# A change to a kernel

A Trainium2 kernel in raw Bass. Each change is traced through the code before it is run; then its result is given, and at the end why.

## The inputs

From the reference program:

~~~python
D_MODEL = 2048
BATCH = 1
SEQ = 256
DEPTH = 2
GLA_H = 4
GLA_DK = 64
GLA_DV = 128
GLA_GATE_RANK = 16
GLA_GATE_TAU = 16.0
GLA_CHUNK = 16
SSD_DINNER = 512
SSD_HD = 64
SSD_H = SSD_DINNER // SSD_HD
SSD_G = 2
SSD_N = 128
SSD_CONV = 4
SSD_CONV_DIM = SSD_DINNER + 2 * SSD_G * SSD_N
SSD_CHUNK = 64
MLA_H = 4
MLA_NOPE = 128
MLA_ROPE = 64
MLA_QK = MLA_NOPE + MLA_ROPE
MLA_V = 128
MLA_Q_LORA = 384
MLA_KV_LORA = 128
DIL_H = 4
DIL_HD = 128
DIL_CONFIGS = ((128, 1), (512, 4), (2048, 16))
DIL_MAX_W = 2048
Q_BLOCK = 128
ROPE_THETA = 10000.0
EPS = 1e-6
D_MIX = GLA_H * GLA_DV + SSD_DINNER + MLA_H * MLA_V + DIL_H * DIL_HD
IN_WIDTHS = (GLA_H * GLA_DV, SSD_DINNER, MLA_H * MLA_V, DIL_H * DIL_HD,
             GLA_H * GLA_DK, GLA_H * GLA_DK, GLA_H * GLA_DV, GLA_GATE_RANK,
             SSD_CONV_DIM, SSD_H,
             MLA_Q_LORA, MLA_KV_LORA, MLA_ROPE,
             DIL_H * DIL_HD, DIL_H * DIL_HD, DIL_H * DIL_HD)
N_IN = sum(IN_WIDTHS)
def setup_inputs(seed: int = 0) -> dict:
    key = jax.random.key(seed)
    ks = jax.random.split(key, 24)
    def nrm(k, shape, scale):
        return jax.random.normal(k, shape, jnp.float32) * scale
    def gain(k, n):
        return 1.0 + nrm(k, (DEPTH, n), 0.02)
    x = nrm(ks[0], (BATCH, SEQ, D_MODEL), 1.0)
    offs = jax.random.randint(ks[1], (BATCH, 1), 0, SEQ, dtype=jnp.int32)
    positions = offs + jnp.arange(SEQ, dtype=jnp.int32)[None, :]
    dt0 = jnp.exp(jax.random.uniform(ks[2], (DEPTH, SSD_H), jnp.float32, math.log(1e-3), math.log(1e-1)))
    return {
        'x': x,
        'positions': positions,
        'ln_g': gain(ks[3], D_MODEL),
        'w_in': nrm(ks[4], (DEPTH, D_MODEL, N_IN), D_MODEL ** -0.5),
        'w_out': nrm(ks[5], (DEPTH, D_MIX, D_MODEL), D_MIX ** -0.5),
        'gla_gate_w2': nrm(ks[6], (DEPTH, GLA_GATE_RANK, GLA_H * GLA_DK), GLA_GATE_RANK ** -0.5),
        'gla_gate_b': nrm(ks[7], (DEPTH, GLA_H * GLA_DK), 0.1),
        'gla_norm_g': gain(ks[8], GLA_DV),
        'ssd_conv_w': nrm(ks[9], (DEPTH, SSD_CONV, SSD_CONV_DIM), SSD_CONV ** -0.5),
        'ssd_conv_b': nrm(ks[10], (DEPTH, SSD_CONV_DIM), 0.02),
        'ssd_dt_bias': dt0 + jnp.log(-jnp.expm1(-dt0)),
        'ssd_A_log': jnp.log(jax.random.uniform(ks[11], (DEPTH, SSD_H), jnp.float32, 1.0, 16.0)),
        'ssd_D': 1.0 + nrm(ks[12], (DEPTH, SSD_H), 0.1),
        'ssd_norm_g': gain(ks[13], SSD_DINNER),
        'mla_q_norm_g': gain(ks[14], MLA_Q_LORA),
        'mla_kv_norm_g': gain(ks[15], MLA_KV_LORA),
        'mla_w_uq': nrm(ks[16], (DEPTH, MLA_Q_LORA, MLA_H * MLA_QK), MLA_Q_LORA ** -0.5),
        'mla_w_ukv': nrm(ks[17], (DEPTH, MLA_KV_LORA, MLA_H * (MLA_NOPE + MLA_V)), MLA_KV_LORA ** -0.5),
        'mla_q_head_g': gain(ks[18], MLA_QK),
        'mla_k_head_g': gain(ks[19], MLA_QK),
        'dil_q_g': gain(ks[20], DIL_HD),
        'dil_k_g': gain(ks[21], DIL_HD),
    }
def setup_inputs(seed=0):
    import zlib
    import numpy as np
    out = dict(_drawn_inputs(seed))
    spreads = {}
    factors = {'gla_gate_b': 3.525,
     'gla_norm_g': 7.82,
     'ssd_conv_b': 3.194,
     'ssd_norm_g': 4.186,
     'mla_q_norm_g': 8.0,
     'mla_kv_norm_g': 8.0,
     'mla_q_head_g': 8.0,
     'mla_k_head_g': 8.0,
     'dil_q_g': 8.0,
     'dil_k_g': 8.0}
    for name, (base, spread) in spreads.items():
        noise = np.random.default_rng([zlib.crc32(name.encode()), seed]).standard_normal(out[name].shape)
        drawn = base * np.exp(spread * noise) if base else spread * noise
        out[name] = jnp.asarray(drawn.astype(out[name].dtype))
    for name, factor in factors.items():
        out[name] = (out[name] * factor).astype(out[name].dtype)
    return out
~~~

## The kernel

This version passes the check below. Parts that the changes do not touch are left out, as marked.

~~~python
from contextlib import ExitStack
import numpy as np
import concourse.bass as bass
from concourse import mybir
ALU = mybir.AluOpType
ACT = mybir.ActivationFunctionType
AX = mybir.AxisListType
F32 = mybir.dt.float32
F32R = mybir.dt.float32r
U8 = mybir.dt.uint8
I32 = mybir.dt.int32
P = 128
S, D, DEPTH = 256, 2048, 2
T = S // P
KT = D // P
# ... lines 16 to 25 left out
N_GATE = 2048
CONV_W = DEPTH * KT
CONV_B = CONV_W + DEPTH * SSD_TAPS * SSD_CT
ROWS = CONV_B + DEPTH * SSD_CT
# ... lines 30 to 39 left out
WB = 512
NARROW = 278
BLOCKS = [("u", N_GATE + c, WB) for c in (0, 1024, 512, 1536, 2048, 2560)]
BLOCKS += [("u", N_GATE + 3072 + i * NARROW, NARROW) for i in range(4)]
# ... lines 44 to 46 left out
for _g in GATE_ORDER:
    GATE_BLOCK[len(BLOCKS)] = _g
    BLOCKS.append(("gate", _g * WB, WB))
N_INB = len(BLOCKS)
OUT_BLOCK = {}
for _c in range(D // WB):
    OUT_BLOCK[len(BLOCKS)] = _c
    BLOCKS.append(("out", _c * WB, WB))
UK = 2
UPB = KT // UK
UNITS = len(BLOCKS) * UPB
U_OUT = N_INB * UPB
RAW, SPLIT = 4, 4
assert UNITS % RAW == 0 and UNITS % SPLIT == 0
# ... lines 61 to 112 left out
X_NEXT = {UNITS - 6: 0, UNITS - 4: 1}
EVAC_AT = {(b + 1) * UPB + 2: b for b in range(N_INB)}
ORDER = {"pe": [], "act": [], "dve": [], "pool": []}
COUNTING = [True]
def build(nc, x_d, pos_d, ln_g, w_in, w_out, gla_w2, gla_b, gla_ng, conv_w, conv_b, dt_bias, A_log, D_d, ssd_ng,
          q_ng, kv_ng, w_uq, w_ukv, q_hg, k_hg, dq_g, dk_g, consts_d, masks_d, out_d):
    ctx = ExitStack()
    with ctx:
        def sb(name, shape, dt=F32):
            return ctx.enter_context(nc.sbuf_tensor(name, shape, dt))
        def sem(name):
            return ctx.enter_context(nc.semaphore(name))
        x = sb("x", [P, T, D])
        raw = sb("raw", [P, RAW, UK, WB])
        w_hi = sb("w_hi", [P, SPLIT, UK, WB], F32R)
        w_lo = sb("w_lo", [P, SPLIT, UK, WB], F32R)
# ... lines 129 to 131 left out
        o = sb("o", [P, 4, T, WB])
# ... lines 133 to 195 left out
        mv = u[:, :, 1536:2048]
        msq = A(6168, 1536, "p (t h d) -> p t h d", t=T, h=4)
        mtmp = [A(i * 512, 512, "p (t h d) -> p t h d", t=T, h=8) for i in range(4)]
        mqT, mkT = two(A(0, 1024), 4), two(A(1024, 1024), 4)
        mrT = A(2048, 1024, "p (a b s) -> p a b s", a=2, b=2)
        mrr = A(2048, 1024, "p (t h d) -> p t h d", t=T, h=8)
        Pb, PT = two(A(4096, 768), 2), two(A(4864, 768), 2)
        cT = two(A(3072, 1024), 4)
        gate = two(A(3072, 1024), 2)
        dqk = u[:, :, COL["dq"]:COL["dq"] + 1024].rearrange("p t (h d) -> p t h d", h=8)
        dv = u[:, :, COL["dv"]:COL["dv"] + 512]
        dsq = A(5632, 1024, "p (t h d) -> p t h d", t=T, h=4)
        dtmp = [A(5632 + i * 512, 512, "p (t h d) -> p t h d", t=T, h=4) for i in range(4)]
        dqT, dkT = two(A(5632, 1024), 4), two(A(6656, 1024), 4)
        def stat(a, n):
            return st[:, a:a + n]
        xss, xrs = stat(0, 2), stat(2, 2)
        gss, grs = stat(4, 8), stat(12, 8)
        dtv, dta, las, gcol, eA, dts = stat(20, 16), stat(36, 16), stat(52, 16), stat(68, 16), stat(84, 8), stat(92, 16)
        bss, brs = stat(108, 4), stat(112, 4)
        css, crs = stat(116, 4), stat(120, 4)
        mx, nm, sm, ri = stat(124, 4), stat(128, 4), (stat(132, 4), stat(140, 4)), stat(136, 4)
        nv = stat(144, 16)
        mss, mrs, dss, drs = (sth[:, 16 * i:16 * i + 16] for i in range(4))
        acc_ps = ctx.enter_context(nc.psum_tensor("gemm", [P, 2, T, WB], F32))
        pair = ctx.enter_context(nc.psum_tensor("pairs", [P, 2, 2, 512], F32))
        ident_in, rows_in, small_in, gate_in, params_in, out_written = (
            sem(k) for k in ("ident_in", "rows_in", "small_in", "gate_in", "params_in", "out_written"))
        x_in = [sem(f"x_in_{c}") for c in range(D // WB)]
        paced, setup_chain = sem("paced"), sem("setup_chain")
        x_updated = sem("x_updated")
        x_turned, x_gained, x_hi, x_lo = sem("x_turned"), sem("x_gained"), sem("x_hi"), sem("x_lo")
        weights_in = [sem(f"weights_in_{i}") for i in range(RAW)]
        hi_done, split_done, unit_used, block_done = sem("hi_done"), sem("split_done"), sem("unit_used"), sem("block_done")
        stage = {e: sem(f"{e}_stages") for e in ORDER}
        setup = {e: sem(f"{e}_setup") for e in ORDER}
        seen = {e: [] for e in ORDER}
        def signal(e, name):
            if COUNTING[0]:
                ORDER[e].append(name)
            else:
                assert ORDER[e][len(seen[e])] == name, (e, name, ORDER[e][len(seen[e])])
            seen[e].append(name)
            return stage[e], 1
        def reached(e, l):
            def f(name):
                n = ORDER[e].index(name) if name in ORDER[e] else 0
                if not COUNTING[0]:
                    assert name in ORDER[e], name
                return stage[e], l * len(ORDER[e]) + n + 1
            return f
        block = ctx.enter_context(nc.Block())
        def weights(l, b, k0):
            kind, c0, w = BLOCKS[b]
            m = w_out if kind == "out" else w_in
            return m[l].rearrange("(k p) n -> p k n", p=P)[:, k0:k0 + UK, c0:c0 + w]
        def x_load(engine, c):
            engine.dma_start(x[:, :, c * WB:(c + 1) * WB],
                             x_d.rearrange("o (t p) n -> p (o t) n", p=P)[:, :, c * WB:(c + 1) * WB]).then_inc(x_in[c], 16)
        N_PARAMS = len(NB) + 2
        @block.sync
        def _(sp):
            sp.dma_start(cst[:, 0:P], consts_d[:, 0:P]).then_inc(ident_in, 16)
            for c in (0, 1):
                x_load(sp, c)
            with sp.Fori(0, DEPTH) as l:
                for n in range(UNITS):
                    b, k0 = n // UPB, n % UPB * UK
                    sp.wait_ge(split_done, l * UNITS + n + 1)
                    if k0 == 0 and BLOCKS[b][1] == 0:
                        sp.sem_inc(paced, 1)
                    sp.dma_start(raw[:, n % RAW, :, 0:BLOCKS[b][2]], weights(l, b, k0)).then_inc(weights_in[n % RAW], 16)
            for c in range(D // WB):
                sp.wait_ge(x_updated, 4 * DEPTH + c + 1)
                sp.dma_start(out_d.rearrange("o (t p) n -> p (o t) n", p=P)[:, :, c * WB:(c + 1) * WB],
                             x[:, :, c * WB:(c + 1) * WB]).then_inc(out_written, 16)
            sp.wait_ge(out_written, 16 * (D // WB))
# ... lines 273 to 281 stand in the diff
            pool.memset(minus_half, -0.5)
            pool.wait_ge(small_in, 16 * 3)
            pool.tensor_copy(lmask[:, :, :].rearrange("p a b -> p (a b)"), A(2560, 1024).bitcast(I32))
            steps = [0]
            def link(ins):
                steps[0] += 1
                ins.then_inc(setup_chain, 1)
                pool.wait_ge(setup_chain, steps[0])
            two_pi = 2 * np.pi
            c1 = 6.28125
            c2 = float(np.float32(np.round((two_pi - c1) * 2 ** 20) / 2 ** 20))
            c3 = float(two_pi - c1 - c2)
            magic = 1.5 * 2.0 ** 23
            af, kf = angle[:, :], A(2048, 256)
            tf = A(2304, 256)
            link(pool.tensor_copy(posf[:, :], posi[:, :]))
            for a in range(2):
                for t in range(T):
                    link(pool.tensor_scalar(af[:, (2 * a + t) * 64:(2 * a + t + 1) * 64], cst[:, C_FR:C_FR + 64], posf[:, t:t + 1], None, ALU.mult))
            link(pool.tensor_scalar(kf[:, 0:128], af[:, 0:128], 1 / two_pi, 0.0, ALU.mult, ALU.add))
            link(pool.tensor_scalar(kf[:, 128:256], af[:, 128:256], 1 / two_pi, 0.25, ALU.mult, ALU.add))
            link(pool.tensor_scalar(kf, kf, magic, None, ALU.add))
            link(pool.tensor_scalar(kf, kf, magic, None, ALU.subtract))
            for c in (c1, c2, c3):
                link(pool.tensor_scalar(tf, kf, c, None, ALU.mult))
                link(pool.tensor_tensor(af, af, tf, ALU.subtract))
            link(pool.tensor_scalar(af[:, 128:256], af[:, 128:256], float(np.pi / 2), None, ALU.add))
            top = float(np.float32(3.1415925))
            pool.tensor_scalar(af, af, top, -top, ALU.min, ALU.max).then_inc(setup["pool"], 1)
            with pool.Fori(0, DEPTH) as l:
                me, act = reached("pool", l), reached("act", l)
                def rsqrt(name, dst, mean):
                    n = mean.shape[-1]
                    pool.wait_ge(*act(name + " sum"))
                    pool.tensor_tensor(nv[:, 0:n], mean, eps[:, 0:n], ALU.add).then_inc(*signal("pool", name + " mean"))
                    pool.wait_ge(*me(name + " mean"))
                    pool.tensor_tensor(dst, nv[:, 0:n], minus_half[:, 0:n], ALU.pow).then_inc(*signal("pool", name))
                    pool.wait_ge(*me(name))
                pool.dma_start(w2[0:GLA_R, :], gla_w2[l]).then_inc(gate_in, 16)
                pool.dma_start(w2[GLA_R:GLA_R + 1, :], gla_b[l].unsqueeze(0)).then_inc(gate_in, 16)
                rsqrt("x rs", xrs, xss)
                for k, src in (("gla_ng", gla_ng), ("ssd_ng", ssd_ng), ("q_ng", q_ng), ("kv_ng", kv_ng), ("q_hg", q_hg),
                               ("k_hg", k_hg), ("dq_g", dq_g), ("dk_g", dk_g), ("dtb", dt_bias), ("alog", A_log), ("D", D_d)):
                    pool.dma_start(bc[k], src[l].partition_broadcast(P)).then_inc(params_in, 16)
                pool.dma_start(wuq[:, :, :], w_uq[l].rearrange("(k p) n -> p k n", p=P)).then_inc(params_in, 16)
                pool.dma_start(wukv[:, :], w_ukv[l]).then_inc(params_in, 16)
                rsqrt("gla rs", grs, gss)
                rsqrt("mla crs", crs, css)
                rsqrt("mla rs 0", mrs[:, 0:8], mss[:, 0:8])
                rsqrt("mla rs 1", mrs[:, 8:16], mss[:, 8:16])
                rsqrt("dil rs 0", drs[:, 0:8], dss[:, 0:8])
                rsqrt("dil rs 1", drs[:, 8:16], dss[:, 8:16])
                rsqrt("ssd rs", brs, bss)
                pool.wait_ge(*reached("dve", l)("yT 3"))
        @block.tensor
        def _(pe):
            pe.sem_inc(unit_used, SPLIT)
            pe.wait_ge(ident_in, 16)
            def xT(j, l):
                if l is None:
                    l = 0
                    pe.wait_ge(x_in[j], 16)
                else:
                    pe.wait_ge(x_updated, 4 * l + j + 1)
                if j >= 2:
                    pe.wait_ge(x_lo, 4 * l + j - 1)
                ps = pair[:, j % 2]
                for kk in range(4):
                    for t in range(T):
                        f = (4 * j + kk) * P
                        last = pe.transpose(ps[:, kk // 2, (kk % 2) * S + t * P:(kk % 2) * S + (t + 1) * P], x[:, t, f:f + P], ident)
                last.then_inc(x_turned, 1)
            for j in range(2):
                xT(j, None)
                if j == 0:
                    pe.wait_ge(rows_in, 16 * 3)
                    pe.transpose(acc_ps[:, 1, 1, 0:ROWS], prow[0:ROWS, :], ident[0:ROWS, 0:ROWS]).then_inc(setup["pe"], 1)
            with pe.Fori(0, DEPTH) as l:
                me, act, dve = reached("pe", l), reached("act", l), reached("dve", l)
                def unit(n):
                    b, k0 = n // UPB, n % UPB * UK
                    w = BLOCKS[b][2]
                    if k0 == 0 and b >= 2:
                        if b - 2 in OUT_BLOCK:
                            pe.wait_ge(x_updated, 4 * (l + 1) + OUT_BLOCK[b - 2] + 1)
                        else:
                            pe.wait_ge(*act(f"evac {b - 2}"))
                    if n == UPB:
                        pe.wait_ge(x_updated, 4 * (l + 1))
                    pe.wait_ge(split_done, l * UNITS + n + 1 + RAW)
                    if n < UPB and n % 2 == 0:
                        pe.wait_ge(x_lo, 4 * l + n // 2 + 1)
                    if U_OUT <= n < U_OUT + UPB and n % 2 == 0:
                        pe.wait_ge(*dve(f"yT {(n - U_OUT) // 2}"))
                    for j in range(UK):
                        k = k0 + j
                        for t in range(T):
                            acc_t = acc_ps[:, b % 2, t, 0:w]
                            tok = slice(t * P, (t + 1) * P)
                            hi, lo = w_hi[:, n % SPLIT, j, 0:w], w_lo[:, n % SPLIT, j, 0:w]
# ... lines 382 to 384 left out
                    last.then_inc(unit_used, 1)
                jobs, now = [0], [0]
                def bank():
# ... lines 388 to 396 left out
                def yT(j):
                    pe.wait_ge(*dve(f"y {j}"))
                    ps = bank()
# ... lines 400 to 404 left out
                def gla_qk():
                    pe.wait_ge(*act("evac 0"))
                    ps = bank()
# ... lines 408 to 413 left out
                def gla_lr():
                    pe.wait_ge(*act("evac 1"))
                    ps = bank()
# ... lines 417 to 419 left out
                def gla_z():
                    pe.wait_ge(*act("gla lr"))
                    pe.wait_ge(gate_in, (l + 1) * 16 * 2)
                    ps = bank()
# ... lines 424 to 426 left out
                def gla_G():
                    pe.wait_ge(*dve("gla la"))
                    ps = bank()
# ... lines 430 to 433 left out
                def gla_level(n):
                    pe.wait_ge(*dve(f"gla W {n}"))
                    ps = bank()
# ... lines 437 to 447 left out
                def gla_diag():
                    ps = bank()
# ... lines 450 to 456 left out
                def gla_out():
                    pe.wait_ge(*dve("gla diag"))
                    pe.wait_ge(*act("gla cross"))
                    ps = bank()
# ... lines 461 to 468 left out
                def ssd_xT(i):
                    pe.wait_ge(*act("evac 4"))
                    ps = bank()
# ... lines 472 to 476 left out
                def ssd_xs():
                    pe.wait_ge(*act("ssd silu 0"))
                    ps = bank()
# ... lines 480 to 483 left out
                def ssd_cum():
                    pe.wait_ge(*dve("ssd la"))
                    ps = bank()
# ... lines 487 to 492 left out
                def ssd_CB():
                    pe.wait_ge(*act("ssd silu 1"))
                    ps = bank()
# ... lines 496 to 499 left out
                def ssd_bcast(g):
                    pe.wait_ge(*act("ssd grow"))
                    ps = bank()
# ... lines 503 to 506 left out
                def ssd_Y(g):
                    pe.wait_ge(*dve(f"ssd M {g}"))
                    pe.wait_ge(*dve("ssd xdt"))
                    ps = bank()
# ... lines 511 to 517 left out
                def mla_cT():
                    pe.wait_ge(*dve("mla cn"))
                    ps = bank()
# ... lines 521 to 525 left out
                def mla_q(t):
                    pe.wait_ge(*act("mla cT"))
                    pe.wait_ge(params_in, (l + 1) * 16 * N_PARAMS)
                    ps = bank()
# ... lines 530 to 533 left out
                def mla_kv(t):
                    ps = bank()
# ... lines 536 to 538 left out
                def heads_T(name, src):
                    ps = bank()
# ... lines 541 to 544 left out
                def scores(m, i, kq, rope):
                    pe.wait_ge(*act("mla rT" if rope else "dil kT"))
                    ps = bank()
# ... lines 548 to 557 left out
                def probs_T(m, i):
                    pe.wait_ge(*(act if m == "mla" else dve)(f"{m} P {i}"))
                    ps = bank()
# ... lines 561 to 564 left out
                def values(m, i, v):
                    pe.wait_ge(*act(f"{m} PT {i}"))
                    ps = bank()
# ... lines 568 to 623 left out
                for n in range(UNITS):
# ... lines 625 to 637 left out
        def _(act_):
# ... lines 639 to 643 left out
            act_.wait_ge(x_in[0], 16)
            for c in (2, 3):
                x_load(act_, c)
            def xT_hi(j, l, units):
                act_.wait_ge(x_gained, 4 * l + j + 1)
                act_.wait_ge(unit_used, units + SPLIT)
# ... lines 650 to 652 left out
            with act_.Fori(0, DEPTH) as l:
                pe, me, dve, pool = reached("pe", l), reached("act", l), reached("dve", l), reached("pool", l)
                def hi(n):
                    w = BLOCKS[n // UPB][2]
                    act_.wait_ge(weights_in[n % RAW], (l * (UNITS // RAW) + n // RAW + 1) * 16)
                    act_.wait_ge(unit_used, l * UNITS + n + 1)
                    A_(w_hi[:, n % SPLIT, :, 0:w], raw[:, n % RAW, :, 0:w], ACT.Copy).then_inc(hi_done, 1)
                def x_stats():
                    act_.wait_ge(x_updated, 4 * (l + 1))
# ... lines 662 to 664 left out
                def yT(j):
                    act_.wait_ge(*pe(f"yT {j}"))
                    act_.wait_ge(unit_used, l * UNITS + (N_INB - 1) * UPB + 2 * (j + 1) + SPLIT)
                    A_(a_hi[:, 4 * j:4 * j + 4, :], pair_of(f"yT {j}").rearrange("p b (k s) -> p (b k) s", k=2), ACT.Copy).then_inc(*signal("act", f"yT {j}"))
                def evac(b):
                    kind, c0, w = BLOCKS[b]
                    act_.wait_ge(unit_used, l * UNITS + (b + 1) * UPB + SPLIT)
# ... lines 672 to 674 left out
                    if kind == "u":
                        for t in range(T):
                            last = A_(u[:, t, c0 - N_GATE:c0 - N_GATE + w], acc_ps[:, b % 2, t, 0:w], ACT.Copy, scale=xrs[:, t:t + 1])
                    else:
                        g = GATE_ORDER.index(GATE_BLOCK[b])
                        act_.wait_ge(*(pe("mla kv 1") if g == 0 else dve(f"gated {GB}" if g == 1 else f"y {GATE_ORDER[g - 1]}")))
                        for t in range(T):
                            last = A_(gate[:, t, :], acc_ps[:, b % 2, t, :], ACT.Silu, scale=xrs[:, t:t + 1])
# ... lines 683 to 731 left out
                def sincos():
                    act_.wait_ge(setup["pool"], 1)
# ... lines 734 to 806 left out
                for n in range(UNITS):
                    hi(n)
                    if n in (3, 5):
                        xT_hi((n + 1) // 2, l, l * UNITS)
# ... lines 811 to 837 left out
                        ssd_xT(1)
                        conv_tap3(1)
                    if n == slot("gla out"):
                        gla_norm()
                    if n == 49:
                        conv_tap3(0)
                    if n == slot("ssd cum"):
                        ssd_cum()
                    if n == 54:
                        ssd_silu(1)
                    if n == 55:
                        sincos()
                    if n == 56:
                        mla_c()
                    if n == 60:
                        ssd_silu(0)
                        act_.preload_act_table_set("natural_log_exp_and_others")
                    if n == 65:
                        ssd_exp(0)
                    if n == 71:
                        ssd_exp(1)
                    if n == slot("mla cT"):
                        mla_cT()
                    for i in range(2):
                        if n == slot(f"mla q {i}"):
                            mla_q(i)
                        if n == slot(f"mla kv {i}"):
                            mla_kv(i)
                    if n == 73:
                        head_sums("mla", 0)
                    if n == 77:
                        head_sums("mla", 1)
                    if n == 80:
                        head_sums("dil", 0)
                    if n == 82:
                        head_sums("dil", 1)
                    if n == slot("mla qT"):
                        heads_T("mla qT", mqT)
                    if n == slot("mla kT"):
                        heads_T("mla kT", mkT)
                    if n == slot("mla rT"):
                        heads_T("mla rT", mrT.rearrange("p a b s -> p (a b) s"))
                    if n == slot("dil qT"):
                        heads_T("dil qT", dqT)
                    if n == slot("dil kT"):
                        heads_T("dil kT", dkT)
                    for m in ("mla", "dil"):
                        for i in range(2):
                            if n == slot(f"{m} S {i}"):
                                probs(m, i)
                            if n == slot(f"{m} PT {i}"):
                                probs_T(m, i)
                    if n == 94:
                        ssd_sq()
                    if n in (UNITS - 3, UNITS - 1):
                        j = (n - UNITS + 3) // 2
                        xT_hi(j, l + 1, l * UNITS + UNITS - UPB + 2 * (j + 1))
        @block.vector
        def _(v):
            v.sem_inc(split_done, RAW)
            v.memset(alrT[:, :], 1.0)
            v.wait_ge(setup["pe"], 1)
            v.tensor_copy(allp[:, :], acc_ps[:, 1, 1, 0:ROWS]).then_inc(setup["dve"], 1)
            v.wait_ge(setup["dve"], 1)
            v.tensor_copy(lng[:, :], allp[:, 0:KT]).then_inc(setup["dve"], 1)
            v.wait_ge(setup["dve"], 2)
            def x_gain(j, l):
                v.wait_ge(x_turned, 4 * l + j + 1)
                if j >= 2:
                    v.wait_ge(x_lo, 4 * l + j - 1)
                g = lng[:, 4 * j:4 * j + 4].unsqueeze(2).to_broadcast([P, 4, S])
                v.tensor_tensor(h_full[j % 2], pair[:, j % 2].rearrange("p b (k s) -> p (b k) s", k=2), g, ALU.mult).then_inc(x_gained, 1)
            def xT_lo(j, l):
                v.wait_ge(x_gained, 4 * l + j + 1)
                v.wait_ge(x_hi, 4 * l + j + 1)
                v.tensor_tensor(a_lo[:, 4 * j:4 * j + 4, :], h_full[j % 2], a_hi[:, 4 * j:4 * j + 4, :].bitcast(F32), ALU.subtract).then_inc(x_lo, 1)
            for j in range(2):
# ... lines 915 to 920 stand in the diff
                sig = lambda name: signal("dve", name)
                v.memset(xc[:, :, 0:3], 0.0).then_inc(*sig("pad"))
                n_w = SSD_TAPS * SSD_CT
                v.tensor_copy(conv_par[:, 0:n_w], allp[:, bass.ds(l * n_w + CONV_W, n_w)])
                v.tensor_copy(conv_par[:, n_w:], allp[:, bass.ds(l * SSD_CT + CONV_B, SSD_CT)]).then_inc(*sig("conv par"))
                def lo(n):
                    w = BLOCKS[n // UPB][2]
                    v.wait_ge(hi_done, l * UNITS + n + 1)
                    TT(w_lo[:, n % SPLIT, :, 0:w], raw[:, n % RAW, :, 0:w], w_hi[:, n % SPLIT, :, 0:w].bitcast(F32), ALU.subtract).then_inc(split_done, 1)
# ... lines 930 to 939 stand in the diff
                    v.wait_ge(*me({GA: "gla o", GB: "ssd y 1", GC: "mla O 1", GD: "dil O 1"}[g]))
                    TT(o[:, g], o[:, g], gate, ALU.mult).then_inc(*sig(f"gated {g}" if g == GB else f"y {g}"))
                def gla_la():
                    v.wait_ge(setup["pool"], 1)
                    v.wait_ge(*act("gla ln"))
                    STT(la, two(pair_of("gla z")[:, 0, :], 2), 0.0, lt, ALU.min, ALU.subtract).then_inc(*sig("gla la"))
                def gla_D(n):
                    B = P >> n
                    g = GT.rearrange("p a s -> p (a s)").rearrange("p (n s) -> p n s", s=2 * B)
                    ref = g[:, :, B - 1:B].to_broadcast([P, S // B, 2 * B])
                    if n == 0:
                        v.wait_ge(*act("gla G"))
                    if n >= 2:
                        v.wait_ge(*me(f"gla W {n - 2}"))
                    TT(Dl[n % 2].rearrange("p (n s) -> p n s", s=2 * B), g, ref, ALU.subtract).then_inc(*sig(f"gla D {n}"))
                def gla_W(n):
                    B = P >> n
                    h = lambda t: t.rearrange("p (n s) -> p n s", s=2 * B)
                    W, E = h(Wl[n % 2]), h(Dl[n % 2])
                    k, q = h(kT.rearrange("p a s -> p (a s)")), h(qT.rearrange("p a s -> p (a s)"))
                    v.wait_ge(*act(f"gla E {n}"))
                    if n < 2:
                        v.wait_ge(*me("gla zero 1"))
                    if n >= 2:
                        v.wait_ge(*pe(f"gla level {n - 2}"))
                    last = TT(W[:, :, 0:B], k[:, :, 0:B], E[:, :, 0:B], ALU.mult)
                    if n == 0:
                        last = TT(W[:, :, B:], q[:, :, B:], E[:, :, B:], ALU.mult)
                    else:
                        for r in range(2):
                            rows = slice(64 * r, 64 * r + 64)
                            for p in range(2):
                                blocks = slice(p * (S // (2 * B)), (p + 1) * (S // (2 * B)))
                                to = Ql[n % 2][rows, r, :, p, :]
                                if B < 64:
                                    to = to.rearrange("p t (n s) -> p t n s", s=B)
                                    qq, ee = (m[rows, blocks, B:].rearrange("p (t n) s -> p t n s", t=T) for m in (q, E))
                                else:
                                    qq, ee = (m[rows, blocks, B:] for m in (q, E))
                                last = TT(to, qq, ee, ALU.mult)
                    last.then_inc(*sig(f"gla W {n}"))
                acc8 = acc.rearrange("p r t a q -> p (r t a) q")
                def gla_merge(n):
                    name = f"gla level {n}" if n < 8 else "gla diag"
                    i = n if n < 8 else 0
                    v.wait_ge(*pe(name))
                    v.wait_ge(*me(f"gla merge {n - 1}" if n > 1 else "gla zero 1"))
                    v.memset(st[:, 160:161], 0.0)
                    ps = pair_of(name).rearrange("p r (c q) -> p (r c) q", c=4)
                    mask = lmask[:, i].unsqueeze(1).to_broadcast([P, 8, P])
                    if n < 8:
                        B = P >> n
                        to, mask = (k.rearrange("p c (n s) -> p c n s", s=2 * B)[:, :, :, B:] for k in (acc8, mask))
                        ps = pair_of(name)[:, 0, :].rearrange("p (c n s) -> p c n s", c=8, s=B)
                    else:
                        to = acc8
                    v.copy_predicated(to, mask, ps).then_inc(*sig(f"gla merge {n}" if n < 8 else "gla diag"))
                def gla_norm():
                    v.wait_ge(*pool("gla rs"))
                    ps = pair_of("gla out")
                    for t in range(T):
                        for h in range(GLA_H):
                            c, j = slice(h * P, (h + 1) * P), t * GLA_H + h
                            last = STT(o[:, GA, t, c], ps[:, t, c], grs[:, j:j + 1], bc["gla_ng"], ALU.mult, ALU.mult)
                    last.then_inc(*sig("gla o"))
                def ssd_dt0():
                    v.wait_ge(*act("evac 4"))
                    v.wait_ge(params_in, (l + 1) * 16 * N_PARAMS)
                    TT(two(dtv, 2), u[:, :, COL["dt"]:COL["dt"] + 8], bc["dtb"].unsqueeze(1).to_broadcast([P, 2, 8]), ALU.add).then_inc(*sig("ssd dt0"))
                def ssd_la():
                    v.wait_ge(*act("ssd ln"))
                    STT(dts, dtv, 0.0, dta, ALU.max, ALU.add).then_inc(*sig("ssd dt"))
                    v.wait_ge(*me("ssd dt"))
                    STT(two(las, 2), two(dts, 2), -1.0, eA.unsqueeze(1).to_broadcast([P, 2, 8]), ALU.mult, ALU.mult).then_inc(*sig("ssd la"))
                def conv_step(i, s):
                    if s == 0:
                        v.wait_ge(*act(f"conv 3 {i}"))
# ... lines 1017 to 1019 left out
                    for f in range(4 * i + s % 2 * 2, 4 * i + s % 2 * 2 + 2):
                        last = STT(conv(f), xc[:, f, j:j + S], tap_weight(j, f), conv(f), ALU.mult, ALU.add)
                    last.then_inc(*sig(f"conv {i} {s}"))
                def ssd_xD():
# ... lines 1024 to 1026 left out
                    TT(ob, ps, bc["D"].unsqueeze(1).unsqueeze(3).to_broadcast([P, T, 8, 64]), ALU.mult).then_inc(*sig("ssd xD"))
                def ssd_xdt():
                    v.wait_ge(*me("ssd xD"))
                    ps = pair_of("ssd xs").rearrange("p t (h c) -> p t h c", h=8)
                    TT(xdt.rearrange("p t (h c) -> p (t h) c", h=8), ps.rearrange("p t h c -> p (t h) c"), dts.unsqueeze(2).to_broadcast([P, 16, 64]), ALU.mult).then_inc(*sig("ssd xdt"))
                def ssd_CB():
                    v.wait_ge(*pe("ssd CB"))
                    mk = cst[:, C_TRI:C_TRI + 384].unsqueeze(1).to_broadcast([P, 2, 384])
                    TT(CBm, pair_of("ssd CB")[:, :, 0:384], mk, ALU.mult).then_inc(*sig("ssd CB"))
# ... lines 1036 to 1045 left out
                def ssd_M(g):
                    v.wait_ge(*act(f"ssd exp {g}"))
                    v.wait_ge(*me("ssd CB"))
                    TT(M[g][:, :, :], M[g][:, :, :], CBm[:, g, :].unsqueeze(1).to_broadcast([P, 4, 384]), ALU.mult).then_inc(*sig(f"ssd M {g}"))
                def ssd_y(g):
# ... lines 1051 to 1053 left out
                    TT(ob, ob, pair_of(f"ssd Y {g}")[:, :, 0:256], ALU.add).then_inc(*sig(f"ssd y {g}"))
                def ssd_norm():
                    v.wait_ge(*pool("ssd rs"))
                    for t in range(T):
                        for g in range(SSD_G):
                            c = slice(g * 256, (g + 1) * 256)
                            last = STT(o[:, GB, t, c], o[:, GB, t, c], brs[:, 2 * t + g:2 * t + g + 1], bc["ssd_ng"][:, c], ALU.mult, ALU.mult)
                    last.then_inc(*sig(f"y {GB}"))
                def mla_cn(t):
                    v.wait_ge(*pool("mla crs"))
                    a, b = (u[:, t, COL[k]:COL[k] + n] for k, n in (("cq", MLA_QL), ("ckv", MLA_KVL)))
                    STT(a, a, crs[:, t:t + 1], bc["q_ng"], ALU.mult, ALU.mult)
                    last = STT(b, b, crs[:, 2 + t:3 + t], bc["kv_ng"], ALU.mult, ALU.mult)
                    if t:
                        last.then_inc(*sig("mla cn"))
                def head_norm(m, i, t):
                    v.wait_ge(*pool(f"{m} rs {i}"))
                    buf, rs = (mqk, mrs) if m == "mla" else (dqk, drs)
                    g = bc[("q_hg", "k_hg")[i] if m == "mla" else ("dq_g", "dk_g")[i]]
                    for h in range(4):
                        j = 8 * i + 4 * t + h
                        last = STT(buf[:, t, 4 * i + h, :], buf[:, t, 4 * i + h, :], rs[:, j:j + 1], g, ALU.mult, ALU.mult)
                    last.then_inc(*sig(f"{m} n {i} {t}"))
                def rope_products(name, after, x1, x2, tmp, nh, hd, step):
                    v.wait_ge(*act("sincos"))
                    v.wait_ge(*me(after))
                    s, c = (sc[:, a, :, 0:64:step].unsqueeze(2).to_broadcast([P, T, nh, hd]) for a in range(2))
                    TT(tmp[0], x1, c, ALU.mult)
                    TT(tmp[1], x2, s, ALU.mult)
                    TT(tmp[2], x2, c, ALU.mult)
                    TT(tmp[3], x1, s, ALU.mult).then_inc(*sig(name + " products"))
                def rope_sums(name, y1, y2, tmp):
                    v.wait_ge(*me(name + " products"))
                    TT(y1, tmp[0], tmp[1], ALU.subtract)
                    TT(y2, tmp[2], tmp[3], ALU.add).then_inc(*sig(name))
                def smax(m, i):
                    v.wait_ge(*pe(f"{m} S {i}"))
                    if i:
                        v.wait_ge(*pe(f"{m} PT {i - 1}"))
                    ps = pair_of(f"{m} S {i}")
                    mk = cmask if m == "mla" else dadd
                    v.memset(st[:, 160:161], 0.0)
                    for r in range(2):
                        for t, (c0, c1) in enumerate(((0, P), (P, P + S))):
                            j = 2 * r + t
                            last = v.tensor_tensor_reduce(out=Pb[:, r, c0:c1], in0=ps[:, r, c0:c1], in1=mk[:, 2 * P - (c1 - c0):], scale=1.0,
                                                          scalar=-3e38, op0=ALU.add, op1=ALU.max, accum_out=mx[:, j:j + 1])
                    last.then_inc(*sig(f"{m} max {i}"))
                    v.wait_ge(*me(f"{m} max {i}"))
                    TS(nm, mx, -SC[m], None, ALU.mult).then_inc(*sig(f"{m} nmax {i}"))
                def taps(i):
                    v.wait_ge(*act(f"dil P {i}"))
                    for r in range(2):
                        for t, (c0, c1) in enumerate(((0, P), (P, P + S))):
                            j = 2 * r + t
                            last = v.tensor_tensor_reduce(out=Pb[:, r, c0:c1], in0=Pb[:, r, c0:c1], in1=dmul[:, 2 * P - (c1 - c0):], scale=1.0,
                                                          scalar=0.0, op0=ALU.mult, op1=ALU.add, accum_out=sm[i][:, j:j + 1])
                    last.then_inc(*sig(f"dil P {i}"))
                def out_heads(m, i):
                    if m == "dil":
                        v.wait_ge(*me(f"dil P {i}"))
                    else:
                        v.wait_ge(*act(f"mla P {i}"))
                    if (m, i) != ("mla", 0):
                        v.wait_ge(*me(f"{m} O 0" if i else "mla O 1"))
                    v.reciprocal(ri, sm[i]).then_inc(*sig(f"{m} ri {i}"))
                    v.wait_ge(*me(f"{m} ri {i}"))
                    v.wait_ge(*pe(f"{m} O {i}"))
                    ps = pair_of(f"{m} O {i}")
                    g = GC if m == "mla" else GD
                    for t in range(T):
                        for r in range(2):
                            h, j = 2 * i + r, 2 * r + t
                            last = TS(o[:, g, t, h * P:(h + 1) * P], ps[:, t, r * P:(r + 1) * P], ri[:, j:j + 1], None, ALU.mult)
                    last.then_inc(*sig(f"{m} O {i}"))
                for n in range(UNITS):
                    lo(n)
                    if n in (3, 5):
                        x_gain((n + 1) // 2, l)
                        xT_lo((n + 1) // 2, l)
# ... lines 1134 to 1141 stand in the diff
                        for i in range(2):
                            v.memset(Wl[i], 0.0)
                            v.memset(Ql[i].rearrange("p r t a s -> p (r t a s)"), 0.0).then_inc(*sig(f"gla zero {i}"))
                    if n == slot("gla G"):
                        gla_D(0)
                        gla_D(1)
                        gla_W(0)
                    for i in range(1, 8):
                        if n == PE_AT[f"gla level {i - 1}"] + 1:
                            if i < 7:
                                gla_D(i + 1)
                            gla_W(i)
                        if n == PE_AT[f"gla level {i}"] + 3:
                            gla_merge(i)
                    if n == slot("gla diag"):
                        gla_merge(8)
                    if n == 45:
                        ssd_dt0()
                    if n == 47:
                        ssd_la()
                    for i in range(2):
                        for s in range(6):
                            if n == (54, 48)[i] + s:
                                conv_step(i, s)
                    if n == slot("gla out", 4):
                        gla_norm()
                    if n == slot("ssd CB"):
                        ssd_CB()
                    for t in range(T):
                        if n == 60 + t:
                            mla_cn(t)
                    for g in range(2):
                        for h in range(4):
                            if n == (62 + h, 69 + h // 2)[g]:
                                ssd_E(g, h)
                        if n == (68, 73)[g]:
                            ssd_M(g)
                    if n == 66:
                        ssd_xD()
                    if n == 67:
                        ssd_xdt()
                    if n == 73:
                        ssd_y(0)
                    if n == 79:
                        ssd_y(1)
                    for t in range(T):
                        if n == 77 + t:
                            head_norm("mla", 0, t)
                        if n == 81 + t:
                            head_norm("mla", 1, t)
                    if n == 83:
                        rope_products("mla rope", "mla n 1 1", mqk[:, :, :, P:P + 32], mqk[:, :, :, P + 32:P + 64], mtmp, 8, 32, 2)
                    if n == 84:
                        rope_sums("mla rope", mrr[:, :, :, 0:32], mrr[:, :, :, 32:64], mtmp)
                    for i in range(2):
                        b = dqk[:, :, 4 * i:4 * i + 4]
                        if n == 86 + i:
                            for t in range(T):
                                head_norm("dil", i, t)
                        if n == 88 + 2 * i:
                            rope_products(f"dil rope {i}", "dil rope 0" if i else "dil n 1 1", b[:, :, :, 0:64], b[:, :, :, 64:128], dtmp, 4, 64, 1)
                        if n == 89 + 2 * i:
                            rope_sums(f"dil rope {i}", b[:, :, :, 0:64], b[:, :, :, 64:128], dtmp)
                    for m in ("mla", "dil"):
                        for i in range(2):
                            if n == slot(f"{m} S {i}"):
                                smax(m, i)
                                if m == "dil":
                                    taps(i)
                            if n == slot(f"{m} O {i}"):
                                out_heads(m, i)
                    if n == 93:
                        gated(GB)
                    if n == 96:
                        ssd_norm()
                    if n == 99:
                        gated(GA)
                    if n == 107:
                        gated(GC)
                    if n == 115:
                        gated(GD)
                    if n == 128:
                        v.wait_ge(x_lo, 4 * (l + 1))
                        v.tensor_copy(lng[:, :], allp[:, bass.ds(l * KT + KT, KT)]).then_inc(*sig("ln gain"))
                        v.wait_ge(*me("ln gain"))
                    if n in (UNITS - 3, UNITS - 1):
# ... lines 1228 to 1234 stand in the diff
_OUTS = [((1, S, D), "float32")]
def kernel(**inputs):
    import concourse.bacc as _bacc
    from concourse.bass_utils import run_bass_kernel_spmd as _run
    consts, masks = tables()
    given = {n: np.ascontiguousarray(inputs[n]) for n in _INS} | {"consts": consts, "masks": masks}
    for counting in (True, False):
        COUNTING[0] = counting
        if counting:
            for e in ORDER:
                ORDER[e].clear()
        nc = _bacc.Bacc("TRN2", target_bir_lowering=False, num_devices=1)
        arrays, args = {}, []
        for name, a in given.items():
            arrays[f"in_{name}_dram"] = a
            args.append(nc.dram_tensor(f"in_{name}_dram", a.shape, mybir.dt.from_np(a.dtype), kind="ExternalInput").ap())
        for i, (shape, dtype) in enumerate(_OUTS):
            args.append(nc.dram_tensor(f"out_{i}_dram", shape, mybir.dt.from_np(np.dtype(dtype)), kind="ExternalOutput").ap())
        build(nc, *args)
    r = _run(nc, [arrays], core_ids=[0])
    return r.results[0]["out_0_dram"]
~~~

## The check

Each version is built for the chip and then run in the instruction-level simulator with its race detector on. The run must end, and the outputs must be finite and agree with the reference within bounds. A version can fail by a data race, a semaphore race, a deadlock, NaN or inf, wrong values, a read of memory that it has not written, or a refusal by the build. The simulator fills memory that was never written with NaN and refuses most reads of bytes that still belong to an earlier tile. The race detector takes semaphore waits and drains, with what follows from them, as order. Queue order serves between TensorE's matmuls and transposes, except in the row-tile case below; on another engine it does not order a compute instruction's write after an earlier compute instruction's read, whatever the distance. It also counts as data races, when nothing orders them, two engines on one PSUM bank and 32-partition quadrant, reads included; two matmuls from different row tiles of one tiling mode into one bank and quadrant; and two Pool instructions in which different Q7 cores both read or both write the same 16 partitions, the cores being counted from each operand's start partition. A wait on an engine's compute instruction covers its earlier compute instructions. Most reads of SBUF or PSUM bytes last written under another tensor's name are refused, padding included.

## Change 1, to the kernel above

~~~diff
--- before.py
+++ after.py
@@ -273,9 +273,7 @@
         @block.gpsimd
         def _(pool):
             pool.dma_start(posi[:, :], pos_d.rearrange("o (t p) -> p (o t)", p=P), allow_slow_non_contiguous=True).then_inc(small_in, 16)
-            for c in (2, 3):
-                pool.wait_ge(x_in[c], 16)
-                pool.sem_inc(x_updated, 3 if c == 2 else 1)
+            pool.wait_ge(x_in[3], 16)
             pool.dma_start(cst[:, P:], consts_d[:, P:]).then_inc(small_in, 16)
             pool.dma_start(A(2560, 1024).bitcast(I32), masks_d).then_inc(small_in, 16)
             pool.memset(eps, EPS)
@@ -915,6 +913,14 @@
                 x_gain(j, 0)
             for j in range(2):
                 xT_lo(j, 0)
+            for c in range(3):
+                v.wait_ge(x_in[c], 16)
+            v.sem_inc(x_updated, 3)
+            v.memset(acc_ps[:, 1], 0.0).then_inc(setup["dve"], 1)
+            def x_update(c, bank, units):
+                v.wait_ge(unit_used, units + SPLIT)
+                part = x[:, :, c * WB:(c + 1) * WB]
+                v.tensor_tensor(part, part, acc_ps[:, bank], ALU.add).then_inc(x_updated, 1)
             with v.Fori(0, DEPTH) as l:
                 pe, act, me, pool = reached("pe", l), reached("act", l), reached("dve", l), reached("pool", l)
                 TT, TS, STT = v.tensor_tensor, v.tensor_scalar, v.scalar_tensor_tensor
@@ -930,10 +936,6 @@
                 def yT(j):
                     v.wait_ge(*act(f"yT {j}"))
                     TT(a_lo[:, 4 * j:4 * j + 4, :], pair_of(f"yT {j}").rearrange("p b (k s) -> p (b k) s", k=2), a_hi[:, 4 * j:4 * j + 4, :].bitcast(F32), ALU.subtract).then_inc(*sig(f"yT {j}"))
-                def x_update(b):
-                    c = OUT_BLOCK[b]
-                    v.wait_ge(unit_used, l * UNITS + (b + 1) * UPB + SPLIT)
-                    TT(x[:, :, c * WB:(c + 1) * WB], x[:, :, c * WB:(c + 1) * WB], acc_ps[:, b % 2, :, :], ALU.add).then_inc(x_updated, 1)
                 def gated(g):
                     b = [k for k in GATE_BLOCK if GATE_BLOCK[k] == g][0]
                     v.wait_ge(*act(f"evac {b}"))
@@ -1134,8 +1136,13 @@
                     for j in range(4):
                         if n == slot(f"yT {j}"):
                             yT(j)
-                    if n % UPB == 2 and n // UPB - 1 >= N_INB:
-                        x_update(n // UPB - 1)
+                    if n == 1:
+                        v.wait_ge(x_in[3], 16)
+                        v.wait_ge(setup["dve"], 3)
+                        x_update(3, 1, l * UNITS)
+                    if n % UPB == 2 and n // UPB - 1 in OUT_BLOCK:
+                        b = n // UPB - 1
+                        x_update(OUT_BLOCK[b], b % 2, l * UNITS + (b + 1) * UPB)
                     if n == slot("gla z"):
                         gla_la()
                         v.memset(acc8, 0.0)
@@ -1228,7 +1235,7 @@
                         j = (n - UNITS + 3) // 2
                         x_gain(j, l + 1)
                         xT_lo(j, l + 1)
-                x_update(len(BLOCKS) - 1)
+            x_update(3, 1, DEPTH * UNITS)
 _INS = ["x", "positions", "ln_g", "w_in", "w_out", "gla_gate_w2", "gla_gate_b", "gla_norm_g", "ssd_conv_w", "ssd_conv_b",
         "ssd_dt_bias", "ssd_A_log", "ssd_D", "ssd_norm_g", "mla_q_norm_g", "mla_kv_norm_g", "mla_w_uq", "mla_w_ukv",
         "mla_q_head_g", "mla_k_head_g", "dil_q_g", "dil_k_g"]
~~~

### Trace

1. The hunks in diff order.
   - Pool setup: the loop that waited `x_in[2]`, `x_in[3]` and added 3 and 1 to `x_updated` becomes one wait on `x_in[3]`.
   - Vector setup: adds waits on `x_in[0..2]`, `v.sem_inc(x_updated, 3)`, a memset of `acc_ps[:, 1]` that increments `setup["dve"]`, and a new `x_update(c, bank, units)`.
   - Inside the loop: the old `x_update(b)` goes.
   - Unit loop: adds an update of chunk 3 at `n == 1` and rewrites the call for the out blocks.
   - Loop tail: the last update leaves the body, and one call follows the loop.

2. Constants. BLOCKS holds 6 wide, 4 narrow, 4 gate and 4 out entries, if GATE_ORDER (left out) names the four groups GA to GD. Then N_INB = 14, UPB = 16/2 = 8, UNITS = 144, U_OUT = 112. Out blocks 14, 15, 16, 17 carry chunks 0, 1, 2, 3 and sit in accumulators 0, 1, 0, 1. Block 17 uses accumulator 1, as `x_update(3, 1, ...)` says.

3. Which calls fire? `n % UPB == 2 and n // UPB - 1 in OUT_BLOCK` is true at n = 122 (b = 14), 130 (15) and 138 (16). Block 17 would need n = 146, so it is left to the next trip's n = 1, or to the call after the loop. The thresholds on `unit_used` are l*144 + 120 + 4, then + 128 + 4 and + 136 + 4, equal to the old ones. Deferred block 17 in trip l = 1 waits for 144 + 4 = 148, the old value of `0*144 + 18*8 + 4`. After the loop the wait is 292, all 288 units plus the initial 4.

4. Count of `x_updated`. Setup gives 3. Trip 0: n = 1 makes 4, n = 122, 130, 138 make 5, 6, 7. Trip 1: n = 1 makes 8, then 9, 10, 11. After the loop, 12. The output queue waits for `4 * DEPTH + c + 1` = 9, 10, 11, 12; each value is produced by the update of that same chunk. `xT(j, l)` needs 4l + j + 1: at l = 0, j = 2 needs 3 (the setup increment), j = 3 needs 4 (chunk 3). At l = 1, j = 0 needs 5, j = 1 needs 6, j = 2 needs 7, j = 3 needs 8. All match their chunks.

5. Is value 3 honest about landed data? The vector queue waits `x_in[0]`, `x_in[1]` and `x_in[2]` at 16 each before `sem_inc`. The increment is made by the sequencer, but it has no engine instruction to certify, only DMA waits that the same sequencer performed. The full 16 means the data has landed, as the Trainium skill's page on DMA states. A reader passing 3 sees chunks 0 to 2; a reader passing 4 also sees `x_in[3]`, through `v.wait_ge(x_in[3], 16)` in front of the first update.

6. First trip values. The update adds `acc_ps[:, 1]` to x chunk 3, so that memory must be zero. `v.memset(acc_ps[:, 1], 0.0)` covers [P, 2, 512], two full banks, in F32, which VectorE may write. The shape equals `part`, [P, 2, 512]. x + 0 leaves x. One operand is in PSUM and one in SBUF, as before.

7. Is the memset ordered against its predecessors? The PE setup transpose wrote `acc_ps[:, 1, 1, 0:ROWS]`; the vector engine waited `setup["pe"]` at 1. The vector copy that read it increments `setup["dve"]`, and `v.wait_ge(setup["dve"], 1)` precedes the memset. The remaining setup transposes use `pair`, a different tensor. Is the memset ordered before its read? A same-engine read after write is not safe by issue order on VectorE. `v.wait_ge(setup["dve"], 3)` counts copy, copy, memset = 3, so the read is closed exactly. In trip 1 the same wait is already met and harmless.

8. Next writer of accumulator 1. PE block 1 starts at n = 8 and has `if n == UPB: pe.wait_ge(x_updated, 4 * (l + 1))`: 4 in trip 0, 8 in trip 1. Both are the deferred updates. Units 0 to 7 use accumulator 0, other banks, so PE and VectorE never share a bank and quadrant during the update. Block 16 waits 4(l+1) + 1 and block 17 waits 4(l+1) + 2, reached at n = 122 and n = 130 on VectorE.

9. Deadlock on PE's side? In trip l the update at n = 1 follows lo(0) and lo(1). Those need hi(0) and hi(1), which wait for `unit_used` 144l + 1 and + 2, met by units of the earlier trip. The update needs 144l + 4, meaning all earlier units and none of this trip. PE unit 143 of trip 0 needs `split_done` 148, which is lo(143), already issued. So even an `xT(3, l)` placed before unit 0 could not close a cycle with the update. PE unit 4 needs `x_lo` 4l + 3, from VectorE at n = 3, after the update; unit 6 needs 4l + 4 from n = 5, where hi(5) wants 144l + 6, units 0 and 1 only. This moves.

10. Deadlock on ACT's side? `x_stats` waits for `x_updated` 4(l + 1), now produced after lo(1), which needs hi(1). If ACT ran `x_stats` between hi(0) and hi(1), ACT would wait for VectorE and VectorE for hi(1). Its call lies in the left-out lines. Printed facts: the dispatcher treats n = 3 and 5 first, and the result `xrs` is first needed by evac 0 at n = 10. A call from n = 1 on is safe, since hi(1) is then issued. The printed lines show no call at n = 0; this stays a residual risk.

11. Setup cycles. VectorE waits `x_in[2]`, which ACT loads after `x_in[0]`. ACT does not need `x_updated` for that load. `x_gain` and `xT_lo` for j = 0, 1 come before the new waits. Pool's remaining `x_in[3]` wait likewise depends only on ACT's load. Dropping Pool's `x_in[2]` wait loses no printed reader's order, since VectorE now supplies it.

12. Accesses to x chunk 3. In trip 0 no reader precedes the write, and the DMA write is waited for. In trip 1 the write follows trip 0's PE transposes and its own earlier write: PE waited for `x_updated` 4 at unit 8, later incremented `unit_used`, and VectorE waits for 148. ACT's stats precede its later hi steps, whose products PE consumed through `split_done`, so that chain also reaches the wait. The final update has the same chain at 292. Chunks 0 to 2 keep their old waits.

13. Semaphore race: every increment of `x_updated` now comes from one queue, 3 first, with the updates separated by waits on PE progress; the first update comes after the `sem_inc` in program order. Values 3 and 4 cannot be swapped. `setup["dve"]` gains a third increment; the printed waits for 1 and 2 precede it, so it cannot satisfy them early.

14. Weighing. Counts, banks, values and order all close. The riskiest new access is the first trip's read of `acc_ps[:, 1]`, closed by `v.wait_ge(setup["dve"], 3)` before it and by PE's `n == UPB` wait after it. The only open point is the unseen place of `x_stats`, which would give a hang only at n = 0. The forecast is that the version passes.

Verdict before the run: it passes the check (chance of passing: 86 in 100).

### Result

The version passed the check.

## Why change 1 passed

A near version failed with a semaphore race:

~~~text
SemaphoreRace: PE (I-1484) waits for semaphore $112 x_updated >= 3, which can be met by Pool (I-1231) (incremented it to 1), Pool (I-1233) (incremented it to 2), Pool (I-1235) (incremented it to 3) and also by Pool (I-1231) (incremented it to 1), Pool (I-1233) (incremented it to 2), DVE (I-5656) (incremented it to 4): on hardware the wait may pass after either.
~~~

From that version to this one:

~~~diff
--- before.py
+++ after.py
@@ -274,7 +274,5 @@
         def _(pool):
             pool.dma_start(posi[:, :], pos_d.rearrange("o (t p) -> p (o t)", p=P), allow_slow_non_contiguous=True).then_inc(small_in, 16)
-            for c in range(3):
-                pool.wait_ge(x_in[c], 16)
-                pool.sem_inc(x_updated, 1)
+            pool.wait_ge(x_in[3], 16)
             pool.dma_start(cst[:, P:], consts_d[:, P:]).then_inc(small_in, 16)
             pool.dma_start(A(2560, 1024).bitcast(I32), masks_d).then_inc(small_in, 16)
@@ -916,4 +914,7 @@
             for j in range(2):
                 xT_lo(j, 0)
+            for c in range(3):
+                v.wait_ge(x_in[c], 16)
+            v.sem_inc(x_updated, 3)
             v.memset(acc_ps[:, 1], 0.0).then_inc(setup["dve"], 1)
             def x_update(c, bank, units):
~~~

The weak point is who increments `x_updated`. In trip 0 the new chunk 3 update at `n == 1` adds to it almost at once, while PE's trip 0 waits for 3 and 4 may still be unmet.

In the near version Pool added 1 three times, after `x_in[0]`, `x_in[1]` and `x_in[2]`. The Vector update waited for `x_in[3]`, `setup["dve"]` at 3 and `unit_used` at 4, none of which follows Pool's third increment. The message shows the result: PE (I-1484) waiting for `x_updated >= 3` could be met by I-1231, I-1233 and I-1235, or by I-1231, I-1233 and DVE (I-5656). The second set does not include the increment behind chunk 2's wait. I-5656 is likely the `n == 1` update, and I-1484 likely the wait in `xT(2, l)` at l = 0.

Here `v.sem_inc(x_updated, 3)` stands on the Vector queue, after its three `x_in` waits and before every `x_update`. Value 3 then has one source, and the update can only make 4. The rule, that a wait must not be met by different increments, comes from the check and the message.

The two zeroed banks of `acc_ps[:, 1]` are protected separately by `v.wait_ge(setup["dve"], 3)`.

On a chip. No chip run of this version is shown, and a pass in the simulator leaves that open.

The trace in hindsight. The forecast was right. Step 13 decided it: every increment of `x_updated` comes from one queue, with 3 first; step 4's counts 3 to 12 recount correctly. Step 9 is false in part: hi(0) and hi(1) wait for values "met by units of the earlier trip". In trip 0 there is none; `pe.sem_inc(unit_used, SPLIT)` supplies 4, which meets 1 and 2. The conclusion stands. Step 10 left the place of `x_stats` open, and the run's end settles that it causes no hang. Step 2 rested on the left-out `GATE_ORDER`, and step 12's claim that ACT's stats come before later hi steps rested on left-out lines. Step 14 ranked the first read of the zeroed `acc_ps[:, 1]` as the riskiest access, while the near version failed on the semaphore.

To carry over. When an update is moved early enough to overlap setup increments of the same counting semaphore, check that the update's increment is ordered after the setup increments or after the waits that count them. Matching totals do not show this.
